# A change to a kernel

A Trainium2 kernel in raw Bass. Each change is traced through the code before it is run; then its result is given, and at the end why.

## The inputs

From the reference program:

~~~python
D_MODEL = 1024
BATCH = 1
SEQ = 256
DEPTH = 2
N_EVEN = (DEPTH + 1) // 2
N_ODD = DEPTH // 2
MEM_LEN = 256
NORM_EPS = 1e-6
MLA_HEADS = 8
MLA_NOPE = 64
MLA_ROPE = 32
MLA_QK = MLA_NOPE + MLA_ROPE
MLA_V = 64
MLA_Q_RANK = 384
MLA_KV_RANK = 256
ROPE_BASE = 10000.0
Q_BLOCK = 128
RW_HEADS = 8
RW_HEAD = 64
RW_DIM = RW_HEADS * RW_HEAD
RW_DECAY_LORA = 64
RW_AAA_LORA = 64
RW_GATE_LORA = 128
RW_LN_EPS = 64e-5
MLA_IN = MLA_Q_RANK + MLA_KV_RANK + MLA_ROPE
RW_IN = 3 * RW_DIM + RW_DECAY_LORA + RW_AAA_LORA + RW_GATE_LORA
EVEN_IN = MLA_IN + RW_IN
EVEN_MIX = MLA_HEADS * MLA_V + RW_DIM
SSM_INNER = 2 * D_MODEL
SSM_HEAD = 64
SSM_HEADS = SSM_INNER // SSM_HEAD
SSM_GROUPS = 4
SSM_STATE = 128
SSM_CONV = 4
SSM_CHUNK = 256
SSM_CONV_DIM = SSM_INNER + 2 * SSM_GROUPS * SSM_STATE
ODD_IN = SSM_INNER + SSM_CONV_DIM + SSM_HEADS
X_HEADS = 4
X_HEAD = 128
X_DIM = X_HEADS * X_HEAD
FFN_HIDDEN = -((-8 * D_MODEL) // (3 * 256)) * 256
EPS = 1e-6
CONV_WIDTH = 4
LRU_BLOCKS = 8
def setup_inputs(seed=0):
    out = dict(first_inputs(seed))
    for name, value in second_inputs(seed + 1).items():
        if name != "x":
            out[name + "_2"] = value
    return out
def setup_inputs(seed=0):
    import zlib
    import numpy as np
    out = dict(_drawn_inputs(seed))
    spreads = {}
    factors = {'mla_q_norm': 3.19,
     'mla_q_hnorm': 3.383,
     'mla_k_hnorm': 4.449,
     'xa_norm_x': 3.919,
     'xa_norm_mem': 2.769,
     'xa_q_hnorm': 3.499,
     'xa_k_hnorm': 3.944,
     'ln_mix_2': 2.69,
     'ln_ffn_2': 2.677,
     'e_lru_b_a_2': 8.0,
     'e_lru_b_i_2': 4.09,
     'e_q_norm_2': 8.0,
     'e_k_norm_2': 8.0,
     'e_sinks_2': 24.368,
     'o_out_norm_2': 21.594}
    for name, (base, spread) in spreads.items():
        noise = np.random.default_rng([zlib.crc32(name.encode()), seed]).standard_normal(out[name].shape)
        drawn = base * np.exp(spread * noise) if base else spread * noise
        out[name] = jnp.asarray(drawn.astype(out[name].dtype))
    for name, factor in factors.items():
        out[name] = (out[name] * factor).astype(out[name].dtype)
    return out
~~~

## The kernel

This version passes the check below. Parts that the changes do not touch are left out, as marked.

~~~python
from contextlib import ExitStack
import numpy as np
import concourse.bass as bass
from concourse import mybir
F32 = mybir.dt.float32
F32R = mybir.dt.float32r
I32 = mybir.dt.int32
U32 = mybir.dt.uint32
ALU = mybir.AluOpType
ACT = mybir.ActivationFunctionType
AX = mybir.AxisListType.X
P = 128
T = 256
TT = T // P
D = 1024
KD = D // P
# ... lines 17 to 21 left out
SLOTS = 4
SLOT = 4096
UNIT = 6144
# ... lines 25 to 28 left out
def shape_constants():
# ... lines 30 to 56 left out
    at, where = 0, {}
    for name, a in parts.items():
        where[name] = (at, a.shape[1])
        at += a.shape[1]
    return np.concatenate([np.asarray(a, np.float32) for a in parts.values()], 1), where
CONSTANTS, CONST_AT = shape_constants()
class Lane:
    def __init__(self, new_semaphore, engine):
        self.new_semaphore, self.engine, self.sem, self.count = new_semaphore, engine, None, 0
    def enter(self, stage):
        self.sem, self.count = self.new_semaphore(f"{stage}_{self.engine}_done"), 0
    def tick(self):
        self.count += 1
        return self.sem, 1
    def at(self):
        return self.sem, self.count
class Bank:
    def __init__(self, ap):
        self.ap, self.free = ap, None
class Slot:
    def __init__(self, ap, low, sem):
        self.ap, self.low, self.sem, self.loads, self.free = ap, low, sem, 0, None
def build(nc, a, out, stages=None):
    with ExitStack() as ctx:
        def new_semaphore(name):
            return ctx.enter_context(nc.semaphore(name))
        def sb(name, cols, dt=F32):
            return ctx.enter_context(nc.sbuf_tensor(name, [P, cols], dt))
        consts = sb("consts", CONSTANTS.shape[1])
        h_sb = sb("h", TT * D)
        xT_base = nc.sbuf_base
        xT_sb = sb("xT", KD * T)
        memT_sb = sb("memT", KD * T)
        ring_base = nc.sbuf_base
        ring = sb("ring", SLOTS * SLOT)
        ring_low = nc.alloc_sbuf_tensor_at("ring_low", [P, SLOTS * SLOT], F32R, offset=ring_base)
        SMALL = 1560
        small = sb("small_tensors", SMALL)
        small_top = [0]
        ARENA = 27040 - SMALL
        arena_base = nc.sbuf_base
        arena = sb("arena", ARENA)
# ... lines 99 to 103 left out
        x_low = in_three(nc.alloc_sbuf_tensor_at("x_low", [P, KD * T], F32R, offset=arena_base + 4 * (ARENA - KD * T)))
        x_parts = (x_high, x_low)
        PIECES, PIECE = 6, 1024
        piece_ring = nc.alloc_sbuf_tensor_at("pieces_high", [P, PIECES * PIECE], F32R,
                                             offset=arena_base + 4 * (ARENA - KD * T - PIECES * PIECE))
# ... lines 109 to 123 left out
        slots = [Slot(ring[:, s * SLOT:(s + 1) * SLOT], ring_low[:, s * SLOT:(s + 1) * SLOT], new_semaphore(f"ring{s}_landed")) for s in range(SLOTS)]
        slot_turn = [0]
        top = [0]
        def room(cols, dt=F32):
            ap = arena[:, top[0]:top[0] + cols]
            top[0] += cols
            assert top[0] <= ARENA, top[0]
            return ap if dt == F32 else ap.bitcast(dt)
        def split_room(name, cols):
            top[0] = -(-top[0] // 8) * 8
            tensor = nc.alloc_sbuf_tensor_at(name, [P, cols], F32R, offset=arena_base + 4 * top[0])
            top[0] += cols
            assert top[0] <= ARENA, top[0]
# ... lines 137 to 142 left out
        def room3(n, m):
            return room(n * m).rearrange("p (n m) -> p n m", m=m)
        V, S, M, G = (Lane(new_semaphore, n) for n in ("vector", "scalar", "tensor", "gpsimd"))
        block = ctx.enter_context(nc.Block())
        waited = {}
# ... lines 148 to 154 left out
        def enter(stage, keep=0):
            before = [lane.at() for lane in (V, S, M, G) if lane.count]
            for lane in (V, S, M, G):
                lane.enter(stage)
            @block.vector
            def _(dve):
                for due in unseen(dve, before):
                    dve.wait_ge(*due)
            @block.scalar
            def _(act):
                for due in unseen(act, before):
                    act.wait_ge(*due)
            @block.tensor
            def _(pe):
                for due in unseen(pe, before):
                    pe.wait_ge(*due)
            @block.gpsimd
            def _(pool):
                for due in unseen(pool, before):
# ... lines 174 to 181 stand in the diff
                ap = small[:, small_top[0]:small_top[0] + cols]
                small_top[0] += cols
                assert small_top[0] <= SMALL, small_top[0]
# ... lines 185 to 190 stand in the diff
                return dst
            def rows(self, src, n):
                return self.load(self.space(n), src.partition_broadcast(P))
            def cols(self, src, n):
                return self.load(self.space(n // P), src.rearrange("(k p) -> p k", p=P))
            def landed(self):
                return self.sem, 16 * self.loads
        def load_weights(src, shape3):
            slot = slots[slot_turn[0] % SLOTS]
            slot_turn[0] += 1
            n = shape3[1] * shape3[2]
            view = slot.ap[0:shape3[0], 0:n].rearrange("p (k n) -> p k n", n=shape3[2])
            low = slot.low[0:shape3[0], 0:n].rearrange("p (k n) -> p k n", n=shape3[2])
            @block.sync
            def _(sp):
                for due in unseen(sp, slot.free):
                    sp.wait_ge(*due)
                sp.dma_start(view, src.rearrange("(k p) n -> p k n", p=shape3[0])).then_inc(slot.sem, 16)
            slot.loads += 1
            return slot, view, low, (slot.sem, 16 * slot.loads)
        def transpose_tiles(src, n_k, ready, dst, gain=None, gain_ready=None):
            marks = []
            for k0 in range(0, n_k, 2):
                ks = range(k0, min(k0 + 2, n_k))
                bank = take_bank()
                @block.tensor
                def _(pe):
                    for due in unseen(pe, bank.free, ready):
                        pe.wait_ge(*due)
                    for k in ks:
                        for t in range(TT):
                            at = (k - k0) * T + t * P
                            last = pe.transpose(bank.ap[:, at:at + P], src[:, t, k * P:(k + 1) * P], ident)
                    last.then_inc(*M.tick())
                turned = M.at()
                if gain is None:
                    @block.scalar
                    def _(act):
                        act.wait_ge(*turned)
                        act.copy(dst[:, k0:k0 + len(ks), :],
                                 bank.ap[:, 0:len(ks) * T].rearrange("p (k t) -> p k t", t=T)).then_inc(*S.tick())
                    bank.free = S.at()
                else:
                    @block.vector
                    def _(dve):
# ... lines 236 to 238 left out
                        for k in ks:
                            dve.tensor_scalar(dst[:, k, :], bank.ap[:, (k - k0) * T:(k - k0 + 1) * T],
# ... lines 241 to 243 left out
        def transpose_split(src, n_k, ready, high, low, gain, gain_ready):
            for k0 in range(0, n_k, 2):
# ... lines 246 to 248 left out
                def _(pe):
                    for due in unseen(pe, bank.free, ready):
                        pe.wait_ge(*due)
                    for k in ks:
                        for t in range(TT):
                            at = (k - k0) * T + t * P
                            last = pe.transpose(bank.ap[:, at:at + P], src[:, t, k * P:(k + 1) * P], ident)
# ... lines 256 to 270 left out
                def _(dve):
# ... lines 272 to 274 left out
                    for k in ks:
                        rest = high[:, k, :].bitcast(F32)
                        if gain is None:
                            dve.tensor_tensor(low[:, k, :], part(k), rest, ALU.subtract).then_inc(*V.tick())
                        else:
                            dve.scalar_tensor_tensor(out=low[:, k, :], in0=part(k), scalar=gain[:, k:k + 1], in1=rest,
                                                     op0=ALU.mult, op1=ALU.subtract).then_inc(*V.tick())
# ... lines 282 to 285 left out
            def _(pool):
                for due in unseen(pool, ready):
                    pool.wait_ge(*due)
                pool.tensor_tensor(x, x, const("minus_half")[:, 0:n], ALU.pow).then_inc(*G.tick())
            return G.at()
        def row_rstd(src, n, ready, eps=EPS):
# ... lines 292 to 294 left out
            def _(act):
                for due in unseen(act, ready):
                    act.wait_ge(*due)
                for t in range(TT):
                    for due in unseen(act, S.at() if t else None):
                        act.wait_ge(*due)
                    act.activation(square, src[:, t, :], ACT.Square, accum_out=rstd[:, t:t + 1]).then_inc(*S.tick())
            summed = S.at()
            @block.vector
            def _(dve):
                dve.wait_ge(*summed)
                dve.tensor_scalar(rstd, rstd, 1.0 / n, eps, ALU.mult, ALU.add).then_inc(*V.tick())
            return rstd, reciprocal_root(rstd, TT, V.at())
        def norm_rows(src, n, ready, eps=EPS):
            rstd, have = row_rstd(src, n, ready, eps)
            scaled = room3(TT, n)
            @block.vector
            def _(dve):
                dve.wait_ge(*have)
                for t in range(TT):
                    dve.tensor_scalar(scaled[:, t, :], src[:, t, :], rstd[:, t:t + 1], None,
                                      ALU.mult).then_inc(*V.tick())
            return scaled, V.at()
        def norm_turned(src, n, ready, dst, gain, gain_ready):
            scaled, have = norm_rows(src, n, ready)
            if not isinstance(dst, tuple):
                return transpose_tiles(scaled, n // P, have, dst, gain, gain_ready)
            return transpose_split(scaled, n // P, have, *dst, gain, gain_ready)
        def project(lhs, n_k, w, n_cols, ready, take, first_col=0, rows=P):
            chunk = 512 if n_k <= 8 else 256
            for c0 in range(0, n_cols, chunk):
                n = min(chunk, n_cols - c0)
                slot, view, _, landed = load_weights(w[:, first_col + c0:first_col + c0 + n], (rows, n_k, n))
# ... lines 328 to 340 left out
        def split_piece(view, low_view, shape, landed, after=None):
# ... lines 342 to 346 left out
            def _(act):
                for due in unseen(act, landed, piece_free[at], after):
                    act.wait_ge(*due)
                act.copy(high, view).then_inc(*S.tick())
            rounded = S.at()
            def take_rest():
                if at % 2 or not on_pool[0]:
                    @block.vector
                    def _(dve):
                        dve.wait_ge(*rounded)
                        dve.tensor_tensor(low_view, view, high.bitcast(F32), ALU.subtract).then_inc(*V.tick())
                    return V.at()
                @block.gpsimd
                def _(pool):
                    pool.wait_ge(*rounded)
                    pool.tensor_tensor(low_view, view, high.bitcast(F32), ALU.subtract).then_inc(*G.tick())
# ... lines 363 to 369 left out
        def project_parts(lhs, n_k, w, n_cols, ready, take, first_col=0, after=None, during={}):
            rows = P
# ... lines 372 to 378 left out
            def split_one(i):
# ... lines 380 to 382 left out
                _, view, low, landed = slot_of_chunk[c0]
# ... lines 384 to 386 left out
            for i, (c0, n, k0, k1) in enumerate(pieces):
# ... lines 388 to 390 left out
                slot, _, low, _ = slot_of_chunk[c0]
# ... lines 392 to 408 left out
        def project_few(w, first_col, n, ready, dst):
            slot, view, low, landed = load_weights(w[:, first_col:first_col + n], (P, KD, n))
# ... lines 411 to 424 left out
            def _(act):
                act.wait_ge(*have)
                act.copy(turned_sb[0:n, :], bank.ap[0:n, 0:T]).then_inc(*S.tick())
# ... lines 428 to 439 left out
            def _(dve):
                dve.wait_ge(*have)
                dve.tensor_copy(dst, bank2.ap[:, 0:TT * n].rearrange("p (t n) -> p t n", t=TT)).then_inc(*V.tick())
# ... lines 443 to 445 left out
        def copy_out(dst):
            def take(ps, mark, t, c0, n):
                flip[0] += 1
                if flip[0] % 2:
                    @block.scalar
                    def _(act):
                        act.wait_ge(*mark)
                        act.copy(dst[:, t, c0:c0 + n], ps).then_inc(*S.tick())
                    return S.at()
                @block.vector
                def _(dve):
                    dve.wait_ge(*mark)
                    dve.tensor_copy(dst[:, t, c0:c0 + n], ps).then_inc(*V.tick())
# ... lines 459 to 462 left out
            def _(dve):
                dve.wait_ge(*mark)
                dve.tensor_tensor(h[:, t, c0:c0 + n], h[:, t, c0:c0 + n], ps, ALU.add).then_inc(*V.tick())
# ... lines 466 to 480 left out
        def head_norm(x, n_heads, width, ready, gain, scratch):
            r, have = per_head_rstd(x, n_heads, width, ready, True, EPS, scratch)
            @block.vector
            def _(dve):
                dve.wait_ge(*have)
                dve.tensor_tensor(x, x, r.unsqueeze(2).to_broadcast([P, n_heads, width]), ALU.mult).then_inc(*V.tick())
                dve.wait_ge(*V.at())
                dve.tensor_tensor(x, x, gain.unsqueeze(1).to_broadcast([P, n_heads, width]), ALU.mult).then_inc(*V.tick())
            return V.at()
        def rotate(x1, x2, cos, sin, shape, ready, scratch):
            a1, a2 = scratch
            @block.vector
            def _(dve):
# ... lines 494 to 501 left out
                dve.tensor_tensor(x1, x1, a1, ALU.subtract).then_inc(*V.tick())
                dve.tensor_tensor(x2, x2, a2, ALU.add).then_inc(*V.tick())
            return V.at()
        def attention(q, k, v, heads, d, dv, scale, y, ready, mask=None, causal=False, sink=None):
# ... lines 506 to 523 left out
                def _(act):
                    for due in unseen(act, turned, qk_used.get(i - 2)):
                        act.wait_ge(*due)
                    act.copy(qk[0:d, :], bank.ap[0:d, :]).then_inc(*S.tick())
# ... lines 528 to 596 left out
                def _(act):
                    for due in unseen(act, turned, pt_used.get(i - 2)):
                        act.wait_ge(*due)
                    act.copy(b["pt"], bank.ap).then_inc(*S.tick())
                bank.free = S.at()
                turned_p[i] = S.at()
            def values(i):
# ... lines 604 to 619 left out
                def _(dve):
# ... lines 621 to 623 left out
                    dve.tensor_tensor(y(i), bank.ap[:, 0:TT * dv].rearrange("p (t n) -> p t n", t=TT),
                                      sm["sum"].unsqueeze(2).to_broadcast([P, TT, dv]), ALU.mult).then_inc(*V.tick())
# ... lines 626 to 632 left out
        def invert(groups):
            r4 = lambda ap: ap.rearrange("p (g n) -> p g n", g=4)
            wide = lambda ap: ap.unsqueeze(1).to_broadcast([P, 4, P])
            for g in groups:
                @block.vector
                def _(dve):
                    for due in unseen(dve, g["ready"]):
                        dve.wait_ge(*due)
                    dve.tensor_tensor(r4(g["X"]), r4(g["N"].ap), wide(const("pair")), ALU.mult).then_inc(*V.tick())
                    dve.tensor_tensor(r4(g["XT"]), g["NT"], wide(const("pair_t")), ALU.mult).then_inc(*V.tick())
                    dve.wait_ge(*V.at())
                    dve.tensor_tensor(r4(g["X"]), r4(g["X"]), wide(ident), ALU.add).then_inc(*V.tick())
                    dve.tensor_tensor(r4(g["XT"]), r4(g["XT"]), wide(ident), ALU.add).then_inc(*V.tick())
                g["N"].free = V.at()
                g["have"] = V.at()
            for n, s in enumerate(LEVELS):
                for g in groups:
                    @block.gpsimd
                    def _(pool):
                        for due in unseen(pool, g["ready"], g.get("level_used")):
                            pool.wait_ge(*due)
                        pool.tensor_tensor(r4(g["NL"]), g["NT"], wide(const(f"level{s}")), ALU.mult).then_inc(*G.tick())
# ... lines 655 to 699 left out
        def mla_and_rwkv():
            QR, KVR, RO, NO, HD = 384, 256, 32, 64, 96
            H = 8
            RW = 512
            MI = QR + KVR + RO
            IN = MI + 3 * RW + 256
            par = Params("mix0")
# ... lines 707 to 709 left out
            gh_q = par.rows(a["mla_q_hnorm"][0], HD)
            gh_k = par.rows(a["mla_k_hnorm"][0], HD)
            pos = par.load(par.space(TT, I32), a["positions"][0].rearrange("(t p) -> p t", p=P))
            yield
            enter("mix0")
            proj = room3(TT, IN)
            y = room3(TT, D)
            keep = top[0]
            normed = norm_turned(h, D, None, x_parts, g_in, par.landed())
            load_the_rest()
            project_parts(x_parts, KD, a["ev_w_in"][0], IN, normed, copy_out(proj))
            have = both()
            top[0] = 14200
            memory_once()
            top[0] = keep
# ... lines 725 to 734 left out
            def _(dve):
                dve.wait_ge(*par.landed())
# ... lines 737 to 745 left out
                dve.tensor_scalar(turns, turns, ROUND, None, ALU.subtract).then_inc(*V.tick())
# ... lines 747 to 752 left out
                dve.wait_ge(*V.at())
                dve.tensor_scalar(turns, tables[0], np.pi, -TWO_PI, ALU.is_gt, ALU.mult).then_inc(*V.tick())
                dve.wait_ge(*V.at())
                dve.tensor_tensor(tables[0], tables[0], turns, ALU.add).then_inc(*V.tick())
                dve.wait_ge(*V.at())
                for x, o in ((tables[0], tables[0]), (ang, tables[1])):
                    dve.tensor_scalar(o, x, 3.1415925, -3.1415925, ALU.min, ALU.max).then_inc(*V.tick())
            reduced = V.at()
            @block.scalar
            def _(act):
                act.wait_ge(*reduced)
# ... lines 764 to 769 stand in the diff
            scratch = room(TT * H * HD).rearrange("p (n m) -> p n m", m=HD)
            flat = lambda x: x.rearrange("p t (h n) -> p (t h) n", n=HD)
            n2 = norm_turned(proj[:, :, QR:QR + KVR], KVR, have, ckvT, g_kv, par.landed())
# ... lines 773 to 778 stand in the diff
            @block.gpsimd
            def _(pool):
                for due in unseen(pool, kv_have):
                    pool.wait_ge(*due)
                for t in range(TT):
                    pool.tensor_copy(kh[t][:, :, 0:NO], kvh[t][:, :, 0:NO]).then_inc(*G.tick())
                    pool.tensor_copy(kh[t][:, :, NO:HD], proj[:, t, QR + KVR:MI].unsqueeze(1).to_broadcast([P, H, RO])
                                     ).then_inc(*G.tick())
            k_have = G.at()
            done_k = head_norm(flat(k), TT * H, HD, k_have, gh_k, scratch)
            hs = [room(H * 16).rearrange("p (h n) -> p h n", h=H) for _ in range(2)]
            for xh in (qh, kh):
                for t in range(TT):
# ... lines 792 to 842 stand in the diff
            def _(act):
                for due in unseen(act, shifted):
                    act.wait_ge(*due)
                act.activation(lora[:, :, 0:64], lora[:, :, 0:64], ACT.Tanh).then_inc(*S.tick())
                act.activation(lora[:, :, 128:256], lora[:, :, 128:256], ACT.Sigmoid).then_inc(*S.tick())
            squashed = S.at()
            lT = room(3 * T).rearrange("p (k t) -> p k t", t=T)
            widths = (64, 64, 128)
            for j, w in enumerate(widths):
                bank = take_bank()
                @block.tensor
# ... lines 854 to 862 left out
                def _(dve):
                    for due in unseen(dve, shifted):
# ... lines 865 to 869 left out
            for j, (w, dst, bias) in enumerate(((64, decay, rows["rw_w0"]), (64, lr, rows["rw_a0"]), (128, gate, None))):
                wt = w2a2[j] if j < 2 else g2
                for t in range(TT):
                    bank = take_bank()
                    @block.tensor
                    def _(pe):
# ... lines 876 to 878 left out
                        pe.wait_ge(*par.landed())
# ... lines 880 to 882 left out
                    def _(dve):
                        dve.wait_ge(*have)
                        if bias is not None:
                            dve.tensor_tensor(dst[:, t, :], bank.ap, bias, ALU.add).then_inc(*V.tick())
                        else:
                            dve.tensor_copy(dst[:, t, :], bank.ap).then_inc(*V.tick())
# ... lines 889 to 891 left out
            def _(act):
                act.wait_ge(*have)
                act.activation(decay, decay, ACT.Sigmoid).then_inc(*S.tick())
                act.activation(lr, lr, ACT.Sigmoid).then_inc(*S.tick())
            sig = S.at()
            scratch = room3(TT, RW)
            by_head = lambda x: x.rearrange("p t (h n) -> p (t h) n", n=N)
            both_tiles = lambda x: x.unsqueeze(1).to_broadcast([P, TT, RW])
            norm = room(TT * H)
            @block.vector
            def _(dve):
                dve.wait_ge(*sig)
                dve.tensor_scalar(decay, decay, -float(np.exp(-0.5)), None, ALU.mult).then_inc(*V.tick())
                dve.tensor_tensor(kk, k, both_tiles(rows["rw_k_k"]), ALU.mult).then_inc(*V.tick())
                dve.wait_ge(*V.at())
                dve.tensor_tensor(scratch, kk, kk, ALU.mult).then_inc(*V.tick())
# ... lines 908 to 911 left out
                dve.tensor_scalar(scratch, lr, 1.0, None, ALU.subtract).then_inc(*V.tick())
                dve.wait_ge(*V.at())
                dve.tensor_tensor(scratch, scratch, both_tiles(rows["rw_k_a"]), ALU.mult).then_inc(*V.tick())
# ... lines 915 to 919 left out
            def _(dve):
                dve.wait_ge(*root)
                dve.tensor_tensor(by_head(kk), by_head(kk), norm.unsqueeze(2).to_broadcast([P, TT * H, N]),
                                  ALU.mult).then_inc(*V.tick())
            have_kk = V.at()
            up, down = room3(TT, RW), room3(TT, RW)
            for t in range(TT):
                bank = take_bank()
                @block.tensor
                def _(pe):
                    for due in unseen(pe, bank.free, log_decay):
                        pe.wait_ge(*due)
                    pe.matmul(bank.ap, const("upto_mid"), decay[:, t, :], start=True, stop=True).then_inc(*M.tick())
                have = M.at()
                @block.scalar
                def _(act):
                    act.wait_ge(*have)
                    act.activation(up[:, t, :], bank.ap, ACT.Exp).then_inc(*S.tick())
                    act.activation(down[:, t, :], bank.ap, ACT.Exp, scale=-1.0).then_inc(*S.tick())
                @block.vector
                def _(dve):
# ... lines 941 to 943 left out
                    dve.tensor_tensor(scratch[:, t, :], bank.ap, decay[:, t, :], ALU.subtract).then_inc(*V.tick())
# ... lines 945 to 947 left out
            def _(act):
                act.wait_ge(*excl)
                act.activation(scratch, scratch, ACT.Exp).then_inc(*S.tick())
# ... lines 951 to 964 left out
            def _(act):
                act.wait_ge(*have)
                act.activation(carry[0:N, :], bank.ap[0:N, 0:H], ACT.Exp).then_inc(*S.tick())
# ... lines 968 to 972 left out
            def _(dve):
# ... lines 974 to 977 left out
                dve.tensor_tensor(rk, rk, both_tiles(r_k), ALU.mult).then_inc(*V.tick())
# ... lines 979 to 982 left out
                dve.tensor_tensor(lr, lr, kk, ALU.mult).then_inc(*V.tick())
                dve.wait_ge(*V.at())
                dve.tensor_tensor(lr, lr, down, ALU.mult).then_inc(*V.tick())
# ... lines 986 to 1028 left out
                        def _(act):
                            for due in unseen(act, turned, idle[g], scaled):
                                act.wait_ge(*due)
                            act.copy(tv[0:N, j, :], bank.ap[0:N, :]).then_inc(*S.tick())
# ... lines 1033 to 1082 left out
                    def _(act):
                        act.wait_ge(*have)
                        act.copy(w["rhs"], bank.ap[:, 0:256]).then_inc(*S.tick())
# ... lines 1086 to 1099 left out
                    def _(act):
                        act.wait_ge(*have)
                        act.copy(w["sa"], bank.ap[:, 0:256]).then_inc(*S.tick())
# ... lines 1103 to 1127 left out
                    def _(act):
                        act.wait_ge(*have)
                        act.copy(y[:, t, hv], bank.ap[:, 0:256]).then_inc(*S.tick())
# ... lines 1131 to 1149 left out
            wide = lambda x: x.unsqueeze(2).to_broadcast([P, H, N])
            @block.vector
            def _(dve):
# ... lines 1153 to 1159 left out
                for t in range(TT):
                    dve.tensor_tensor(yh[t], yh[t], wide(sv[:, t, :]), ALU.subtract).then_inc(*V.tick())
# ... lines 1162 to 1170 left out
            def _(dve):
                dve.wait_ge(*root)
                for t in range(TT):
                    dve.tensor_tensor(yh[t], yh[t], wide(sv[:, t, :]), ALU.mult).then_inc(*V.tick())
                    dve.tensor_tensor(sh[t], vh[t], wide(bv[:, t, :]), ALU.mult).then_inc(*V.tick())
                dve.wait_ge(*V.at())
                dve.tensor_tensor(y, y, both_tiles(rows["rw_ln_g"]), ALU.mult).then_inc(*V.tick())
                dve.tensor_tensor(spare, spare, both_tiles(rows["rw_ln_b"]), ALU.add).then_inc(*V.tick())
# ... lines 1179 to 1181 left out
                dve.tensor_tensor(y, y, gate, ALU.mult).then_inc(*V.tick())
        after_take = []
        def project_turned(w, first_col, n_tiles, ready, take):
            behind = []
            for c0 in range(0, n_tiles, 4):
                slot, view, _, landed = load_weights(w[:, first_col + c0 * P:first_col + (c0 + 4) * P], (P, KD, 4 * P))
# ... lines 1188 to 1205 left out
        def project_turned_parts(w, first_col, n_tiles, ready, take):
            behind, split, parts_ready, loaded = [], {}, {}, {}
            def split_one(i):
# ... lines 1209 to 1211 left out
                _, view, low, landed = loaded[c0]
# ... lines 1213 to 1216 left out
            for i in range(n_tiles):
                run_ahead(i, n_tiles, split_one, split, parts_ready)
                slot, _, low, _ = loaded[i // 4 * 4]
# ... lines 1220 to 1238 left out
        def conv_project(w, first_col, n_tiles, taps, bias, params_ready, ready, func, finish, turned_by=project_turned):
# ... lines 1240 to 1242 left out
            def take(i, ps, mark):
# ... lines 1244 to 1259 left out
                def squash(dst, after):
                    @block.scalar
                    def _(act):
# ... lines 1263 to 1265 left out
                        act.activation(dst, raw[b], func).then_inc(*S.tick())
# ... lines 1267 to 1273 left out
        def softplus(x, scratch, ready):
# ... lines 1275 to 1284 left out
            def _(act):
                act.wait_ge(*have)
                act.activation(e, e, ACT.Exp, scale=-1.0).then_inc(*S.tick())
            have = S.at()
            @block.vector
            def _(dve):
                dve.wait_ge(*have)
                dve.tensor_scalar(w, e, 1.0, None, ALU.add).then_inc(*V.tick())
            have = V.at()
            @block.scalar
            def _(act):
                act.wait_ge(*have)
                act.activation(lw, w, ACT.Ln).then_inc(*S.tick())
            have = S.at()
            @block.vector
            def _(dve):
                dve.wait_ge(*have)
                dve.tensor_scalar(w, w, 1.0, None, ALU.subtract).then_inc(*V.tick())
# ... lines 1303 to 1315 left out
        def mamba():
            INNER, NH, HDM, GR, NS = 2048, 32, 64, 4, 128
# ... lines 1318 to 1337 left out
            BT = room(GR * T).rearrange("p (g t) -> p g t", t=T)
            CT = room(GR * T).rearrange("p (g t) -> p g t", t=T)
            z = room3(TT, INNER)
            def finish(i, squash, done, free, keep_mark):
                if i >= 16:
                    dst = (BT if i < 20 else CT)[:, (i - 16) % 4, :]
# ... lines 1344 to 1357 left out
                    def _(act):
                        act.wait_ge(*turned)
                        act.copy(x[:, :, i * P:(i + 1) * P], bank.ap[:, 0:T].rearrange("p (t n) -> p t n", t=TT)).then_inc(*S.tick())
# ... lines 1361 to 1368 left out
            wide = lambda r: r.unsqueeze(1).to_broadcast([P, TT, NH])
            made = {}
            def step_sizes():
                @block.vector
                def _(dve):
                    for due in unseen(dve, dt_have):
                        dve.wait_ge(*due)
                    dve.tensor_tensor(dt, dt, wide(dtb), ALU.add).then_inc(*V.tick())
                @block.scalar
                def _(act):
                    act.activation(alog, alog, ACT.Exp).then_inc(*S.tick())
# ... lines 1380 to 1416 left out
            def _(act):
                for due in unseen(act, z_have):
                    act.wait_ge(*due)
                act.activation(z, z, ACT.Silu).then_inc(*S.tick())
# ... lines 1421 to 1432 left out
                def _(act):
                    act.wait_ge(*have)
                    act.copy(cb[g], bank.ap[:, 0:384]).then_inc(*S.tick())
# ... lines 1436 to 1441 left out
            def decays(i):
# ... lines 1443 to 1452 left out
                def _(dve):
# ... lines 1454 to 1456 left out
                    dve.scalar_tensor_tensor(out=seg[b][:, 0:P], in0=bank.ap[:, 0:P], scalar=cum["ap"][:, 0, i:i + 1],
                                             in1=const("after_neg"), op0=ALU.subtract, op1=ALU.add).then_inc(*V.tick())
                    dve.tensor_scalar(seg[b][:, P:T], bank.ap[:, P:T], cum["ap"][:, 0, i:i + 1], None,
                                      ALU.subtract).then_inc(*V.tick())
                    dve.scalar_tensor_tensor(out=seg[b][:, T:T + P], in0=bank.ap[:, P:T],
                                             scalar=cum["ap"][:, 1, i:i + 1], in1=const("after_neg"),
                                             op0=ALU.subtract, op1=ALU.add).then_inc(*V.tick())
# ... lines 1464 to 1466 left out
                def _(act):
                    act.wait_ge(*have)
                    act.activation(seg[b], seg[b], ACT.Exp).then_inc(*S.tick())
# ... lines 1470 to 1527 left out
            def _(dve):
                dve.wait_ge(*summed)
                dve.tensor_scalar(r, r, 1.0 / 512, EPS, ALU.mult, ALU.add).then_inc(*V.tick())
            root = reciprocal_root(r, TT * GR, V.at())
            @block.vector
            def _(dve):
                dve.wait_ge(*root)
                dve.tensor_tensor(y8, y8, r.unsqueeze(2).to_broadcast([P, TT * GR, 512]), ALU.mult).then_inc(*V.tick())
# ... lines 1536 to 1553 left out
            def _(dve):
                dve.wait_ge(*have)
                dve.tensor_copy(cum, bank.ap[:, 0:2 * n].rearrange("p (t n) -> p t n", t=TT)).then_inc(*V.tick())
# ... lines 1557 to 1569 left out
            def _(dve):
                dve.wait_ge(*have)
                dve.tensor_copy(cumT[0:n, :], bank.ap[0:n, 0:T]).then_inc(*V.tick())
            bank.free = V.at()
            return {"ap": cumT, "ready": V.at()}, {"ap": cum, "ready": copied}
        def cross(layer):
# ... lines 1576 to 1589 left out
            def _(dve):
                dve.wait_ge(*par.landed())
                for k in range(KD):
                    dve.tensor_scalar(mT[:, k, :], memT[:, k, :], g_m[:, k:k + 1], None, ALU.mult).then_inc(*V.tick())
# ... lines 1594 to 1617 left out
            def _(dve):
                dve.wait_ge(*have)
                for t in range(TT):
                    dve.tensor_scalar(mem[:, t, :], mem[:, t, :], rstd[:, t:t + 1], None, ALU.mult).then_inc(*V.tick())
            return transpose_tiles(mem, KD, V.at(), memT)
        def swiglu(stage, gain, src, n_pairs):
# ... lines 1624 to 1636 left out
            up_landed = [new_semaphore(f"{stage}_up{b}_landed") for b in range(2)]
            down_landed = [new_semaphore(f"{stage}_down{b}_landed") for b in range(2)]
            up_done, silu_done, product_done, hh_done, hl_done, down_done = (
                new_semaphore(f"{stage}_{n}_done") for n in ("up", "silu", "product", "hidden_high", "hidden_low", "down"))
            up_high, up_low, down_high, down_low = (
                new_semaphore(f"{stage}_{n}_done") for n in ("up_high", "up_low", "down_high", "down_low"))
            units = [ring[:, b * UNIT:(b + 1) * UNIT] for b in range(2)]
            low = [ring_low[:, b * UNIT:(b + 1) * UNIT] for b in range(2)]
# ... lines 1645 to 1658 left out
            def _(sp):
                for due in unseen(sp, ring_before):
                    sp.wait_ge(*due)
                def up_columns(i, b):
                    c = i * (4 * P) + b * (2 * P)
                    if not (isinstance(i, int) and i == 0):
                        sp.wait_ge(up_done, i * 4 + (2 * b - 2))
                    sp.dma_start(wg[b], src("gate", c).rearrange("(k p) n -> p k n", p=P)).then_inc(up_landed[b], 16)
                    sp.dma_start(wu[b], src("up", c).rearrange("(k p) n -> p k n", p=P)).then_inc(up_landed[b], 16)
                def body(i, first, count):
                    for b in range(count // 2):
# ... lines 1670 to 1672 left out
                        if not first:
                            sp.wait_ge(down_done, i * 4 + (2 * b - 2))
                        sp.dma_start(wd[b], src("down", c).rearrange("(k p) n -> p k n", p=P)).then_inc(down_landed[b], 16)
# ... lines 1676 to 1678 left out
            def _(pe):
# ... lines 1680 to 1695 left out
                def down(i, j, start=False, stop=False):
# ... lines 1697 to 1700 left out
                    for t in range(TT):
                        for n in range(2):
                            rows, cols = slice(t * P, (t + 1) * P), slice(n * 512, (n + 1) * 512)
# ... lines 1704 to 1743 left out
            def _(dve):
                def up_parts(i, b):
                    for n in range(2):
                        c = slice(n * 2048, (n + 1) * 2048)
                        dve.wait_ge(up_high, i * 4 + (2 * b + n + 1))
                        dve.tensor_tensor(low[b][:, c], units[b][:, c], high[b][:, c].bitcast(F32),
                                          ALU.subtract).then_inc(up_low, 1)
                def body(i, first, count):
                    if first:
                        up_parts(0, 0)
                    for j in range(count):
# ... lines 1755 to 1764 left out
                        dve.tensor_tensor(hl[j], hid[j], hh[j].bitcast(F32), ALU.subtract).then_inc(hl_done, 1)
                        if j % 2 == 1:
                            dve.wait_ge(down_high, i * 2 + (b + 1))
                            dve.tensor_tensor(low[b][:, 4096:6144], units[b][:, 4096:6144],
                                              high[b][:, 4096:6144].bitcast(F32), ALU.subtract).then_inc(down_low, 1)
# ... lines 1770 to 1779 left out
        def experts_by_tile():
            E, FE, C = 8, 3584, 512
            NC = FE // C
            MAX_TILES = TT * 2 + E - 1
            TILES = MAX_TILES + 1
# ... lines 1785 to 1797 left out
            rows = room3(TT, D)
# ... lines 1799 to 1801 left out
            def _(dve):
                dve.wait_ge(*have)
                for t in range(TT):
                    dve.tensor_scalar(rows[:, t, :], h[:, t, :], rstd[:, t:t + 1], None, ALU.mult).then_inc(*V.tick())
            normed = transpose_tiles(rows, KD, V.at(), xT, g_col, par.landed())
            @block.vector
            def _(dve):
                dve.wait_ge(*normed)
                dve.wait_ge(*par_row.landed())
                dve.tensor_tensor(rows, rows, g_row.unsqueeze(1).to_broadcast([P, TT, D]), ALU.mult).then_inc(*V.tick())
# ... lines 1812 to 1828 left out
            def _(dve):
# ... lines 1830 to 1837 left out
                dve.tensor_tensor(w2, best[:, :, 1], best[:, :, 0], ALU.subtract).then_inc(*V.tick())
# ... lines 1839 to 1841 left out
            def _(act):
                act.wait_ge(*have)
                act.activation(w2, w2, ACT.Exp).then_inc(*S.tick())
# ... lines 1845 to 1879 left out
            off, low = (room(TILES * E).rearrange("p (n e) -> p n e", e=E) for _ in range(2))
# ... lines 1881 to 1947 left out
            SLOTS_HERE = 7
# ... lines 1949 to 1953 left out
            landed = [new_semaphore(f"moe_raw{s}_landed") for s in range(SLOTS_HERE)]
# ... lines 1955 to 1966 left out
            def _(sp):
                for due in unseen(sp, ring_before, before_moe):
                    sp.wait_ge(*due)
                def body(i, first):
                    e = sp.value_load(expert_row[0:1, bass.ds(i, 1)], min_val=0, max_val=E - 1)
                    for u in range(HALVES):
# ... lines 1973 to 1977 left out
                        if p == D_:
                            src = w[bass.ds(e * FE + (c * C + part * C // 2), C // 2), :]
                            width = D
                        else:
                            src = w[bass.ds(e * D + part * D // 2, D // 2), c * C:(c + 1) * C]
# ... lines 1983 to 2159 left out
        def lru_and_window():
# ... lines 2161 to 2178 left out
            def _(dve):
                dve.memset(blocks_a, 0.0).then_inc(*V.tick())
                dve.memset(blocks_i, 0.0).then_inc(*V.tick())
            zeroed = V.at()
            @block.gpsimd
            def _(pool):
                pool.wait_ge(*zeroed)
# ... lines 2186 to 2192 left out
            def _(dve):
                dve.wait_ge(*par.landed())
                dve.tensor_scalar(lam, lam, -1.0, None, ALU.mult).then_inc(*V.tick())
# ... lines 2196 to 2198 left out
            gate = room3(NT4, T)
            qkv = room3(TT, (H + 2 * KVH) * N)
            y = room3(TT, H * N)
            keep = top[0]
# ... lines 2203 to 2221 left out
                def _(act):
                    act.wait_ge(*mark)
                    act.activation(gate[:, i, :], ps, ACT.Gelu_apprx_tanh).then_inc(*S.tick())
# ... lines 2225 to 2276 left out
            def _(act):
                act.wait_ge(*have)
                act.activation(root, root, ACT.Sqrt).then_inc(*S.tick())
# ... lines 2280 to 2297 left out
        def deltanet():
# ... lines 2299 to 2314 left out
            keep = top[0]
# ... lines 2316 to 2330 left out
                    def _(act):
                        act.wait_ge(*turned)
                        act.copy(qkv[:, :, i * P:(i + 1) * P], bank.ap[:, 0:T].rearrange("p (t n) -> p t n", t=TT)).then_inc(*S.tick())
# ... lines 2334 to 2342 left out
            wide = lambda r: r.unsqueeze(1).to_broadcast([P, TT, H])
# ... lines 2344 to 2346 left out
                def _(dve):
                    for due in unseen(dve, small_have):
                        dve.wait_ge(*due)
                    dve.tensor_tensor(ld, gab[:, :, W:W + H], wide(dtb), ALU.add).then_inc(*V.tick())
# ... lines 2351 to 2369 left out
                def _(act):
                    act.wait_ge(*mark)
                    act.activation(gab[:, t, c0:c0 + n], ps, ACT.Silu).then_inc(*S.tick())
                return S.at()
            scratch = room3(TT, W)
            def norm_of(j, t):
                def write():
# ... lines 2377 to 2416 left out
            def _(act):
                act.wait_ge(*have)
                act.activation(grow, cum, ACT.Exp).then_inc(*S.tick())
                act.activation(to_end, to_end, ACT.Exp).then_inc(*S.tick())
# ... lines 2421 to 2434 left out
            def _(dve):
                dve.wait_ge(*have)
                dve.tensor_copy(cumT[0:H, :], bank.ap[0:H, 0:T]).then_inc(*V.tick())
                dve.tensor_copy(betaT[0:H, :], bank.ap[0:H, T:2 * T]).then_inc(*V.tick())
# ... lines 2439 to 2486 left out
                    def _(act):
                        act.wait_ge(*have)
                        act.activation(w["DT"], w["DT"], ACT.Exp).then_inc(*S.tick())
# ... lines 2490 to 2580 left out
                    def _(act):
                        for due in unseen(act, have, idle[g]):
                            act.wait_ge(*due)
                        act.copy(w["new"], bank.ap).then_inc(*S.tick())
# ... lines 2585 to 2628 left out
            def _(dve):
                for due in unseen(dve, V.at(), gate_have):
                    dve.wait_ge(*due)
                dve.tensor_tensor(y, y, gab[:, :, 0:W], ALU.mult).then_inc(*V.tick())
# ... lines 2633 to 2639 left out
        def _(sp):
            sp.dma_start(consts[:], a["constants"]).then_inc(const_sem, 16)
            sp.dma_start(h, a["x"][0].rearrange("(t p) d -> p t d", p=P)).then_inc(x_sem, 16)
        @block.vector
        def _(dve):
            dve.wait_ge(const_sem, 16)
            dve.wait_ge(x_sem, 16)
        @block.scalar
        def _(act):
            act.wait_ge(const_sem, 16)
            act.wait_ge(x_sem, 16)
        @block.tensor
        def _(pe):
            pe.wait_ge(const_sem, 16)
            pe.wait_ge(x_sem, 16)
        @block.gpsimd
        def _(pool):
            pool.wait_ge(const_sem, 16)
            pool.wait_ge(x_sem, 16)
        F = 2816
        def ffn_src(layer):
            w13, w2 = a["ffn_w13"][layer], a["ffn_w2"][layer]
            def src(which, c):
# ... lines 2663 to 2715 left out
~~~

## The check

Each version is built for the chip and then run in the instruction-level simulator with its race detector on. The run must end, and the outputs must be finite and agree with the reference within bounds. A version can fail by a data race, a semaphore race, a deadlock, NaN or inf, wrong values, a read of memory that it has not written, or a refusal by the build. The simulator fills memory that was never written with NaN and refuses most reads of bytes that still belong to an earlier tile.

## Change 1, to the kernel above

~~~diff
--- before.py
+++ after.py
@@ -174,8 +174,9 @@
                     pool.wait_ge(*due)
             top[0] = keep
         class Params:
-            def __init__(self, stage, local=False):
+            def __init__(self, stage, local=False, by_sync=False):
                 self.sem, self.loads, self.local = new_semaphore(f"{stage}_params_landed"), 0, local
+                self.by_sync = by_sync
             def space(self, cols, dt=F32):
                 if self.local:
                     return room(cols, dt)
@@ -185,6 +186,11 @@
                 return ap if dt == F32 else ap.bitcast(dt)
             def load(self, dst, src):
                 self.loads += 1
+                if self.by_sync:
+                    @block.sync
+                    def _(sp):
+                        sp.dma_start(dst, src, allow_slow_non_contiguous=True).then_inc(self.sem, 16)
+                    return dst
                 @block.gpsimd
                 def _(pool):
                     pool.dma_start(dst, src, allow_slow_non_contiguous=True).then_inc(self.sem, 16)
@@ -764,6 +770,10 @@
                 for x in tables:
                     act.activation(x, x, ACT.Sin).then_inc(*S.tick())
             rope_ready = S.at()
+            before_norms = top[0]
+            loaded, mu, mu_slot = rwkv_load(have)
+            write_shift = rwkv_shift(proj[:, :, MI:IN], have, loaded[0], mu, mu_slot)
+            top[0] = before_norms
             n1 = norm_turned(proj[:, :, 0:QR], QR, have, cqT, g_q, par.landed())
             project(cqT, 3, a["mla_w_uq"][0], H * HD, n1, copy_out(q))
             q_have = both()
@@ -773,6 +783,7 @@
             done_q = head_norm(flat(q), TT * H, HD, q_have, gh_q, scratch)
             project(ckvT, 2, a["mla_w_ukv"][0], H * 128, n2, copy_out(kv))
             kv_have = both()
+            write_shift()
             kvh = [kv[:, t, :].rearrange("p (h n) -> p h n", h=H) for t in range(TT)]
             qh = [q[:, t, :].rearrange("p (h n) -> p h n", h=H) for t in range(TT)]
             kh = [k[:, t, :].rearrange("p (h n) -> p h n", h=H) for t in range(TT)]
@@ -792,51 +803,72 @@
                     cos, sin = (x[:, t, :].unsqueeze(1).to_broadcast([P, H, 16]) for x in tables)
                     rotated = rotate(xh[t][:, :, NO:NO + 16], xh[t][:, :, NO + 16:HD], cos, sin, None,
                                      [done_q, done_k, rope_ready, V.at()], hs)
+            top[0] = before_norms
             attention(lambda t, i: qh[t][:, i, :], lambda t, i: kh[t][:, i, :], lambda t, i: kvh[t][:, i, NO:128],
                       H, HD, 64, HD ** -0.5, lambda i: y[:, :, i * 64:(i + 1) * 64], rotated,
                       mask=const("causal"), causal=True)
-            rwkv(proj[:, :, MI:IN], y[:, :, RW:2 * RW], keep)
+            rwkv(proj[:, :, MI:IN], y[:, :, RW:2 * RW], keep, loaded)
             y_have = both()
             turned = transpose_split(y, KD, y_have, *x_parts, None, None)
             project_parts(x_parts, KD, a["ev_w_out"][0], D, turned, add_to_h, after=y_have)
-        def rwkv(p, y, keep):
-            RW, H, N = 512, 8, 64
-            enter("rwkv", keep)
-            par = Params("rwkv", local=True)
+        def rwkv_load(have):
+            RW = 512
+            par = Params("rwkv", local=True, by_sync=True)
+            slot = slots[slot_turn[0] % SLOTS]
+            slot_turn[0] += 1
+            @block.sync
+            def _(sp):
+                for due in unseen(sp, have, slot.free):
+                    sp.wait_ge(*due)
+            mu = par.load(slot.ap[:, 0:3 * RW + 256], a["rw_mu"][0].partition_broadcast(P))
+            top[0] = ARENA - 3 * RW - 7 * RW
+            w2a2 = [par.load(room(RW)[0:64, :], a[n][0]) for n in ("rw_w2", "rw_a2")]
+            g2 = par.load(room(RW), a["rw_g2"][0])
             names = ("rw_w0", "rw_a0", "rw_k_k", "rw_k_a", "rw_ln_g", "rw_ln_b")
             dead_rows = arena[:, top[0]:top[0] + 4 * RW]
             rows = {n: par.rows(a[n][0], RW) for n in names}
             r_k = par.rows(a["rw_r_k"][0].rearrange("h n -> (h n)"), RW)
-            decay, lr, gate, kk = (room3(TT, RW) for _ in range(4))
-            base = top[0]
-            w2a2 = [par.load(room(RW)[0:64, :], a[n][0]) for n in ("rw_w2", "rw_a2")]
-            g2 = par.load(room(RW), a["rw_g2"][0])
-            mark0 = top[0]
-            mu = par.rows(a["rw_mu"][0], 3 * RW + 256)
-            prev = room3(TT, 3 * RW + 256)
+            return (par, rows, r_k, w2a2, g2, dead_rows), mu, slot
+        def rwkv_shift(p, have, par, mu, mu_slot):
+            slot = slots[slot_turn[0] % SLOTS]
+            slot_turn[0] += 1
+            wide = p.shape[2]
+            prev = slot.ap[:, 0:TT * wide].rearrange("p (t n) -> p t n", t=TT)
             shift_sem = new_semaphore("rwkv_shift_landed")
             @block.vector
             def _(dve):
+                for due in unseen(dve, slot.free):
+                    dve.wait_ge(*due)
                 dve.memset(prev[0:1, 0, :], 0.0).then_inc(*V.tick())
             zeroed = V.at()
             @block.scalar
             def _(act):
+                for due in unseen(act, have, slot.free):
+                    act.wait_ge(*due)
                 act.dma_start(prev[1:P, 0, :], p[0:P - 1, 0, :]).then_inc(shift_sem, 16)
                 act.dma_start(prev[1:P, 1, :], p[0:P - 1, 1, :]).then_inc(shift_sem, 16)
                 act.dma_start(prev[0:1, 1, :], p[P - 1:P, 0, :]).then_inc(shift_sem, 16)
-            @block.vector
-            def _(dve):
-                for due in unseen(dve, (shift_sem, 48)):
-                    dve.wait_ge(*due)
-                dve.wait_ge(*par.landed())
-                dve.wait_ge(*zeroed)
-                dve.tensor_tensor(prev, prev, p, ALU.subtract).then_inc(*V.tick())
-                dve.wait_ge(*V.at())
-                dve.tensor_tensor(prev, prev, mu.unsqueeze(1).to_broadcast([P, TT, 3 * RW + 256]), ALU.mult).then_inc(*V.tick())
-                dve.wait_ge(*V.at())
-                dve.tensor_tensor(p, p, prev, ALU.add).then_inc(*V.tick())
-            shifted = V.at()
-            top[0] = mark0
+            def write():
+                @block.vector
+                def _(dve):
+                    for due in unseen(dve, (shift_sem, 48)):
+                        dve.wait_ge(*due)
+                    dve.wait_ge(*par.landed())
+                    dve.wait_ge(*zeroed)
+                    dve.tensor_tensor(prev, prev, p, ALU.subtract).then_inc(*V.tick())
+                    dve.wait_ge(*V.at())
+                    dve.tensor_tensor(prev, prev, mu.unsqueeze(1).to_broadcast([P, TT, wide]), ALU.mult).then_inc(*V.tick())
+                    dve.wait_ge(*V.at())
+                    dve.tensor_tensor(p, p, prev, ALU.add).then_inc(*V.tick())
+                slot.free = mu_slot.free = V.at()
+            return write
+        def rwkv(p, y, keep, loaded):
+            RW, H, N = 512, 8, 64
+            enter("rwkv", keep)
+            par, rows, r_k, w2a2, g2, dead_rows = loaded
+            shifted = None
+            decay, lr, gate, kk = (room3(TT, RW) for _ in range(4))
+            base = top[0]
             r, k, v = (p[:, :, i * RW:(i + 1) * RW] for i in range(3))
             lora = p[:, :, 3 * RW:]
             @block.scalar
~~~

### Trace

1. The hunks in order.
   - `Params` gains `by_sync`, and `load` can now issue its DMA from SP on the same `self.sem`.
   - After `rope_ready`, `rwkv_load(have)` and `rwkv_shift(...)` are called, and `top[0]` returns to `before_norms`.
   - `write_shift()` is called after `project(ckvT, ...)` and `kv_have`.
   - `top[0] = before_norms` is set before `attention`, and `rwkv` receives `loaded`.
   - `rwkv_load` takes one ring slot for `mu` and the top 5120 arena columns for `w2a2`, `g2`, six rows and `r_k`.
   - `rwkv_shift` takes a second ring slot for `prev`, with a memset on DVE and three DMAs from ACT on `shift_sem`. Its `write` does the three DVE ops and sets both slots' `free`.
   - `rwkv` drops its own loads, sets `shifted = None` and moves `base` down.

2. Does the arena tail fit? `ARENA = 27040 - 1560 = 25480`. `top[0] = ARENA - 1536 - 3584 = 20360`. The rooms are 512+512 (`w2a2`), 512 (`g2`), 6*512 and 512, which is 5120, so the end is 25480. The assertion `top[0] <= ARENA` holds with equality. `dead_rows` is taken at 21896, where `rows` begins, and covers the first four rows as before.

3. What else lives in columns 20360 to 25480? `x_low` occupies 23432..25480, and `pieces_high` occupies 17288..23432. Both served the input projection. The SP block waits for `have` ahead of these loads, and SP issues the later loads only after that wait. `have = both()` follows the projection's evacuation, which follows the matmuls that read these bytes. The body of `both` is left out; nothing printed speaks against it. This closes on `for due in unseen(sp, have, slot.free)`.

4. Does the rwkv stage still fit under the tail? `proj` is 2*2464 = 4928 columns and `y` is 2048, so `keep` is 6976. Four rooms of 1024 give `base = 11072`. Space up to 20360 is 9288, and the former space from `mark0` (16192) to 25480 was also 9288. From `base` to the live rows at 21896 there are 10824 columns, equal to the former 25480 - 14656. The totals agree. How the left-out lines use `base` cannot be seen.

5. Does `top[0] = before_norms` before `attention` expose `scratch` or `hs`? The first printed attention write is the ACT copy into `qk`, which waits for `turned`. Its readiness argument is `rotated`, the DVE mark after the last use of `scratch` and `hs`. The lines between are left out; no fault shows.

6. Are the new operands legal? `mu` needs 3*512+256 = 1792 columns and `prev` needs 2*1792 = 3584; a slot has 4096. The SP loads are plain DRAM to SBUF copies, and the ACT DMAs are SBUF to SBUF moves with dim 0 as partitions, without cast or accumulate. `shift_sem` gets 3*16 = 48, which matches `(shift_sem, 48)`. `par.landed()` waits for all of the params' loads: mu, two, one, six, one, so 11*16 = 176. These counts close.

7. Is `shifted = None` safe? The ACT reader is `unseen(act, shifted)`, and `unseen` already receives `None` elsewhere. `enter("rwkv", keep)` makes the vector, scalar, tensor and gpsimd engines wait for the mix0 marks, including the V count that contains the shift. This closes on the `before` list in `enter`.

8. Who owns the two ring slots while `mu` and `prev` are live? `rwkv_load` takes `slots[slot_turn[0] % SLOTS]`; call it slot s. `rwkv_shift` takes s+1. Neither sets `free` at that point. The only assignment is `slot.free = mu_slot.free = V.at()` inside `write`, executed when `write_shift()` is called.

9. Which loads stand between? `project` uses `chunk = 512 if n_k <= 8 else 256` and one `load_weights` per chunk.
   - `project(cqT, 3, ..., H * HD, ...)` has 768 columns: c0 = 0 (n = 512) and c0 = 512 (n = 256). It takes slots s+2 and s+3.
   - `project(ckvT, 2, ..., H * 128, ...)` has 1024 columns: c0 = 0 and c0 = 512. Its turns are s+4 and s+5, and with `SLOTS = 4` those are s and s+1.
   
   So the second projection loads weights into the slots of `mu` and `prev`. `write_shift()` stands one line after `kv_have`, later than both loads.

10. Does a wait hold these loads back? `load_weights` does `for due in unseen(sp, slot.free)`. At that moment `slot.free` is still the mark of the user before `rwkv_load`, which the SP wait in `rwkv_load` already covered for slot s. For s+1 it is likewise an old mark. Neither names the memset, `shift_sem`, `par.sem` or the DVE shift.

11. The bytes. Each kv chunk is `[128, 2, 512]`, 1024 columns. The load to slot s covers columns 0..1023 of `mu`'s 1792. The load to s+1 covers columns 0..1023 of `prev[:, 0, :]`. The DVE ops `dve.tensor_tensor(prev, prev, p, ALU.subtract)` and the multiply by `mu` read and write these columns afterwards.

12. Could queue order rescue it? For slot s, both DMAs are issued from SP. The Trainium skill's DMA page says that two DMAs through the same queue are not ordered in their writes and that only the completion semaphore orders them. SP never waits for `par.sem` between them. For slot s+1, the writers are the DVE memset, three ACT DMAs and an SP DMA. SP waits for none of the first four, so those overlapping writes are unordered.

13. Would the values survive by luck? `project` must land its weights before PE reads them, and DVE reaches the shift only afterwards. Even on a kindly ordered run, `mu` columns 0..1023 would hold `mla_w_ukv` values, or the kv matmul would read `mu` values. Wrong values would follow, but the unordered writes to the same bytes come earlier, at the transfers themselves.

14. Remaining: the `write` shift alters `proj[:, :, MI:IN]`, while the Pool copy reads `QR + KVR:MI`; these are disjoint. The ACT DMAs read `p` before `write` through `shift_sem`. No fault there.

15. Ranking. The slot reuse of steps 9 to 12 is certain on every schedule, because the turn count is fixed at build time. No build refusal, missing increment or unwritten read stands ahead of it. The race detector should report the weight load against the `mu` load or the `prev` writes first; corrupted values are the secondary effect. The forecast is a data race in SBUF.

Verdict before the run: it fails with a data race (chance of passing: 4 in 100).

### Result

The version failed with a data race.

~~~text
RaceCondition: Single-core race (core 0)
WRITE(ring) without proper synchronization with prior op WRITE(ring) that updates rwkv_params_landed to 16, but this WRITE only waited on rwkv_params_landed >= 0. Both are SDMA packets (numbered per (queue, engine) ring, over the whole run, in the order their producers registered them): prior is packets on HWDGE queue of SP (qSPDynamicHW) engines 0,1,2,3,4,5,6,7,8,9,10,11,12,13,14,15 (#7 on engine 0); current is packets on HWDGE queue of SP (qSPDynamicHW) engines 0,1,2,3,4,5,6,7,8,9,10,11,12,13,14,15 (#20 on engine 0): same ring (engine 0), but no packet from #7 up to (not including) #20 carri [cut]
Prior Instruction I-942 :  SP DMACopy out=[dt.float32@ring_set+4096:[[16384, 128], [1, 1792]]] in=[dt.float32@in_rw_mu_set:[[0, 128], [1, 1792]]] queue=qSPDynamicHW mode=Copy oob_is_err=True cce_op=AluOpType.bypass single_packet=False ant_dge_precooked=True  update:S[rwkv_params_landed]+=16
Current Instruction I-1124 :  SP DMACopy out=[dt.float32@ring_set+4096:[[16384, 128], [512, 2], [1, 512]]] in=[dt.float32@in_mla_w_ukv_set:[[1024, 128], [131072, 2], [1, 512]]] queue=qSPDynamicHW mode=Copy oob_is_err=True cce_op=AluOpType.bypass single_packet=False ant_dge_precooked=True  update:S[ring1_landed]+=16
~~~

## Trying a fix

Step 9 found it: ring_set+4096 is slot 1, where the `mu` load, I-942, meets the first `mla_w_ukv` chunk, I-1124, with no wait on rwkv_params_landed. `free` must be marked before that load, so `write_shift()` belongs ahead of the projection; this also covers `prev`.

~~~diff
--- before.py
+++ after.py
@@ -782,7 +782,7 @@
             n2 = norm_turned(proj[:, :, QR:QR + KVR], KVR, have, ckvT, g_kv, par.landed())
             done_q = head_norm(flat(q), TT * H, HD, q_have, gh_q, scratch)
+            write_shift()
             project(ckvT, 2, a["mla_w_ukv"][0], H * 128, n2, copy_out(kv))
             kv_have = both()
-            write_shift()
             kvh = [kv[:, t, :].rearrange("p (h n) -> p h n", h=H) for t in range(TT)]
             qh = [q[:, t, :].rearrange("p (h n) -> p h n", h=H) for t in range(TT)]
~~~

Both slots carry the DVE mark of the shift before the two kv loads, so SP waits for the last reads of `mu` and `prev`. The shift needs only 48 and 176 on semaphores whose DMAs are issued earlier, so no cycle appears. The shifted columns start at `MI` and stay apart from the normalised ones. The remaining risk is a second fault behind the first, in the reuse from `base` or `before_norms` by left-out lines. Chance of passing: 80 in 100.

The patched version passed the check.

The clean run confirms that no second fault sat behind the first on this check; the patched version was not run on a chip. The patch cures the fault for `mu` and `prev`. It gives up the freedom to load the `ckvT` weights and project them ahead of the shift. "The shift needs only 48 and 176" is false: `write` also has `dve.wait_ge(*zeroed)`, met by the earlier memset on DVE. The forecast's risk about `base` and `before_norms` was a guess at left-out lines.

## Why change 1 failed

The deciding rule, in the message and on the Trainium skill's DMA page, is that one queue does not order two DMAs' writes; a wait for the first one's completion does. Before the change `mu` and `prev` lay in the arena, out of the ring's reach.

A chip is harmed: DVE reads `mu` after the weights were loaded over it, and a late `mu` write would instead spoil the weights.

The trace in hindsight. Steps 8 to 10 decided it: slots s and s+1 recur at turns s+4 and s+5 with a stale `free`. The message fixes s at 1.

Step 12: "SP waits for none of the first four, so those overlapping writes are unordered" counts four earlier writers. The load covers columns 0..1023 of `prev[:, 0, :]`, as step 11 says. Of the four, the memset and the first ACT DMA touch those; the other two write `prev[..., 1, :]`, columns 1792 to 3583. Two overlap.

Steps 3, 4 and 5 rested partly on left-out lines (`both`, uses of `base`, attention). The patched version keeps that arena layout and ran clean in the simulator. The wrong values of step 13 were not seen in a run.

To carry over. When long-lived data is put in a rotating buffer, count at build time how many other takers come between its allocation and the line that sets its `free` mark, and compare that count with the number of slots.
